# A change to a kernel

A Trainium2 kernel in Tile for eight cores. Each change is traced through the code before it is run; then its result is given, and at the end why.

## The inputs

From the reference program:

~~~python
D_MODEL = 2048
BATCH = 1
SEQ = 256
DEPTH = 2
N_MIXERS = 2
N_CONV_LAYERS = (DEPTH + 1) // 2
N_RWKV_LAYERS = DEPTH // 2
CONV_WIDTH = 3
HEAD_SIZE = 64
N_HEADS = D_MODEL // HEAD_SIZE
D_DECAY_LORA = 96
D_AAA_LORA = 96
D_GATE_LORA = 256
D_FF = 5632
RMS_EPS = 1e-6
GN_EPS = 64e-5
L2_EPS = 1e-12
kernel_name = "hybrid_shortconv_rwkv7_convffn"
_first_inputs = setup_float32
_narrow_inputs = setup_float32
~~~

The reference program's inputs, by name, type and shape, before any split over the cores:

~~~text
x: bfloat16 [1, 256, 2048]
norm_g: bfloat16 [2, 4, 2048]
sc_w_in: bfloat16 [1, 2048, 6144]
sc_conv: bfloat16 [1, 3, 2048]
sc_w_out: bfloat16 [1, 2048, 2048]
rw_mu: bfloat16 [1, 6, 2048]
rw_wr: bfloat16 [1, 2048, 2048]
rw_wk: bfloat16 [1, 2048, 2048]
rw_wv: bfloat16 [1, 2048, 2048]
rw_wo: bfloat16 [1, 2048, 2048]
rw_w0: bfloat16 [1, 2048]
rw_w1: bfloat16 [1, 2048, 96]
rw_w2: bfloat16 [1, 96, 2048]
rw_a0: bfloat16 [1, 2048]
rw_a1: bfloat16 [1, 2048, 96]
rw_a2: bfloat16 [1, 96, 2048]
rw_g1: bfloat16 [1, 2048, 256]
rw_g2: bfloat16 [1, 256, 2048]
rw_kk: bfloat16 [1, 2048]
rw_ka: bfloat16 [1, 2048]
rw_rk: bfloat16 [1, 32, 64]
rw_gn_g: bfloat16 [1, 2048]
rw_gn_b: bfloat16 [1, 2048]
ffn_w_up: bfloat16 [2, 2048, 11264]
ffn_conv: bfloat16 [2, 3, 11264]
ffn_conv_b: bfloat16 [2, 11264]
ffn_w_down: bfloat16 [2, 5632, 2048]
~~~

## The kernel

This version passes the check below. Parts that the changes do not touch are left out, as marked.

~~~python
from concourse import mybir
import concourse.bass as bass
ALU = mybir.AluOpType
AF = mybir.ActivationFunctionType
BF = mybir.dt.bfloat16
F32 = mybir.dt.float32
I32 = mybir.dt.int32
AXX = mybir.AxisListType.X
G = [list(range(8))]
AX = ("core_a", "core_b", "hbm")
D = 2048
KD = 16
# ... lines 13 to 68 left out
class Eng:
    def __init__(self, plan, eng, name, lazy):
        self._p, self._e, self._n, self._lazy = plan, eng, name, lazy
    def __getattr__(self, f):
# ... lines 73 to 75 left out
        def call(*a, **k):
# ... lines 77 to 87 left out
            elif self._n == "DVE":
# ... lines 89 to 99 left out
def kernel(tc, ins, outs):
# ... lines 101 to 103 left out
    V, S, P, T = (Eng(plan, e, n, False) for e, n in engs)
    v, s_, p_, t_ = (Eng(plan, e, n, True) for e, n in engs)
# ... lines 106 to 109 left out
    with ExitStack() as es:
        const = es.enter_context(tc.sbuf_pool(name="const", bufs=1))
        wts = es.enter_context(tc.sbuf_pool(name="wts", bufs=1))
        acts = es.enter_context(tc.sbuf_pool(name="acts", bufs=1))
        ex = es.enter_context(tc.sbuf_pool(name="ex", bufs=2))
        wk = es.enter_context(tc.sbuf_pool(name="wk", bufs=2))
        sm = es.enter_context(tc.sbuf_pool(name="sm", bufs=2))
        dr = es.enter_context(tc.tile_pool(name="dr", bufs=1, space=bass.MemoryType.DRAM))
        pps = es.enter_context(tc.psum_pool(name="pps", bufs=1))
        rings = {}
        def ring(name, dt, n):
            t = pps.tile([128, 512 if dt == F32 else 1024], dt, tag=name, bufs=n, name=name)
# ... lines 122 to 125 left out
            q.append(k)
# ... lines 127 to 129 left out
        def abank(dt=F32, h=0):
            return ring(f"ax_{h}", dt, 1)
        def tbank(dt=F32):
            return ring("tx", dt, 2)
        ident = const.tile([128, 128], BF, name="ident")
        V.memset(ident[:], 1.0)
        P.affine_select(out=ident[:], in_=ident[:], pattern=[[-1, 128]], compare_op=ALU.is_equal, fill=0.0,
                        base=0, channel_multiplier=1)
        slots = {}
        def wtile(shape, dt, tag, name):
            t = wts.tile(shape, dt, tag=tag, name=name)
            k = plan.key(t[:])
            if tag in slots:
                plan.used[k] = plan.last.get(slots[tag], 0.0)
# ... lines 144 to 157 stand in the diff
        V.memset(vr4[:], 0.0)
        chain = []
        def wdma(dst, src, paced=True):
            i = nc.sync.dma_start(out=dst, in_=src)
            n = 2 * free_size(dst) * 128 / 330e3
            k = plan.key(dst)
            plan.dma = max(plan.dma, plan.used.get(k, 0.0)) + n
            plan.ready[k] = ("DMA", plan.dma + 2.0)
            if paced and len(chain) >= 3:
                tc.add_manual_dep(i.ins, chain[-3].name,
                                  mybir.DependencyInfo(mybir.DependencyClass.Sync, mybir.DependencyReason.DATA),
                                  reason="pace")
            chain.append(i.ins)
        def kp(ap):
            return ap.rearrange("(k p) c -> p k c", p=128)
        xpad = dr.tile([8, D], BF, name="xpad")
        zrow = ex.tile([1, D], BF, tag="big", bufs=5, name="zrow")
        V.memset(zrow[:], 0.0)
        vr5 = vrs[:6, 4, :]
        P.dma_start(out=vr5[:], in_=ins["sc_conv"][0].rearrange("t (m c) -> (t m) c", c=128))
        P.dma_start(out=xpad[0:1, :], in_=zrow[:])
        P.dma_start(out=xpad[1:8, :], in_=ins["x"][0, 15:127:16, :])
        for n, nm in enumerate(("rw_w0", "rw_a0", "rw_kk", "rw_ka", "rw_gn_g", "rw_gn_b")):
            P.dma_start(out=vr3[6 + 2 * n:8 + 2 * n, :], in_=ins[nm].rearrange("a (m c) -> (a m) c", c=128))
        P.dma_start(out=vr3[18:20, :], in_=ins["rw_rk"][0].rearrange("(m q) c -> m (q c)", q=2))
        vr2 = vrs[:96, 1, :]
        for g, (j0, n) in enumerate(((1, 1), (4, 2), (2, 1), (0, 1), (3, 1))):
            r0 = (0, 1, 3, 4, 5)[g] * 16
            P.dma_start(out=vr2[r0:r0 + 16 * n, :], in_=ins["rw_mu"][0, j0:j0 + n].rearrange("j (k c) -> (j k) c", c=128))
        Win = wtile([128, KD, 768], BF, "wA", "Win")
        for j in (1, 2, 0):
            for kh in range(2):
                wdma(Win[:, 8 * kh:8 * kh + 8, 256 * j:256 * j + 256],
                     kp(ins["sc_w_in"][0, 1024 * kh:1024 * kh + 1024, bass.ds(pid * 256 + 2048 * j, 256)]), False)
        Wout = wtile([128, 2, D], BF, "wo", "wout")
        wdma(Wout[:], kp(ins["sc_w_out"][0]), False)
        x17s = []
        for h in range(2):
            x17 = ex.tile([32, D], BF, tag="big", bufs=5, name="x17")
            x17s.append(x17)
            if h == 0:
                nc.sync.dma_start(out=x17[0:1, :], in_=xpad[bass.ds(pid, 1), :])
                nc.sync.dma_start(out=x17[1:17, :], in_=ins["x"][0, bass.ds(pid * 16, 16), :])
            else:
                nc.sync.dma_start(out=x17[0:17, :], in_=ins["x"][0, bass.ds(pid * 16 + 127, 17), :])
        fc = ins["ffn_conv"].rearrange("l t c -> (l t) c")
        fb = ins["ffn_conv_b"]
        small = []
        for gu in range(2):
            b0 = 48 * gu
            o = pid * FL + 5632 * gu
            for dst, src in ((vr4[b0:b0 + 30, :], fc[:, bass.ds(o, 640)].rearrange("a (m c) -> a m c", c=128)),
                             (vr4[30:36, 64 * gu:64 * gu + 64], fc[:, bass.ds(o + 640, 64)]),
                             (vr4[b0 + 36:b0 + 46, :], fb[:, bass.ds(o, 640)].rearrange("a (m c) -> a m c", c=128)),
                             (vr4[46:48, 64 * gu:64 * gu + 64], fb[:, bass.ds(o + 640, 64)])):
                small.append(lambda dst=dst, src=src: nc.sync.dma_start(out=dst, in_=src))
# ... lines 214 to 227 left out
            w = wtile([128, 6, D], BF, "wD", name)
# ... lines 229 to 254 left out
        P.affine_select(out=nup[:], in_=nup[:], pattern=[[1, 128]], compare_op=ALU.is_gt, fill=0.0,
                        base=0, channel_multiplier=-1)
        nlo = const.tile([128, 128], BF, name="nlo")
        P.memset(nlo[:], -1.0)
        P.affine_select(out=nlo[:], in_=nlo[:], pattern=[[-1, 128]], compare_op=ALU.is_gt, fill=0.0,
                        base=0, channel_multiplier=1)
        iup = const.tile([128, 128], BF, name="iup")
        P.memset(iup[:], 1.0)
        P.affine_select(out=iup[:], in_=iup[:], pattern=[[1, 128]], compare_op=ALU.is_ge, fill=0.0,
                        base=0, channel_multiplier=-1)
        m_dT = const.tile([128, 128], BF, name="m_dT")
        P.tensor_tensor(out=m_dT[:], in0=nup[:], in1=b8[:], op=ALU.mult)
        m_d = const.tile([128, 128], BF, name="m_d")
        P.tensor_tensor(out=m_d[:], in0=nlo[:], in1=b8[:], op=ALU.mult)
        m_l3 = const.tile([128, 128], BF, name="m_l3")
        P.tensor_tensor(out=m_l3[:], in0=nlo[:], in1=b32[:], op=ALU.mult)
        m_l2 = const.tile([128, 128], BF, name="m_l2")
        P.tensor_tensor(out=m_l2[:], in0=m_l3[:], in1=m_d[:], op=ALU.subtract)
        P.tensor_tensor(out=m_l3[:], in0=nlo[:], in1=m_l3[:], op=ALU.subtract)
        P.tensor_scalar(out=cenm[:], in0=b64[:], scalar1=-1.0 / 64, scalar2=None, op0=ALU.mult)
        P.tensor_tensor(out=cenm[:], in0=ident[:], in1=cenm[:], op=ALU.add)
        hind = const.tile([128, 2], BF, name="hind")
        V.tensor_copy(hind[:], b64[:, 0:128:64])
        def bc4(m):
            return m[:].unsqueeze(1).to_broadcast([128, 4, 128])
        def vec_T(rows, n, name):
            ps = abank(BF)
            T.transpose(ps[:, :n], rows[:n, :], ident[:n, :n])
            t = const.tile([128, n], F32, name=name)
            V.tensor_copy(t[:], ps[:, :n])
            return t
        RS = 0.375
        def rsqrt_g(src, pp, n, eps, op=ALU.add, pre=None, out=None):
            x = src
            if pre is not None or eps is not None:
                xt_ = sm.tile([128, n], F32, name="nx")
                x = xt_[:pp]
                if pre is not None:
                    yield v.tensor_scalar(out=x, in0=src, scalar1=pre, scalar2=eps, op0=ALU.mult, op1=op)
                else:
                    yield v.tensor_scalar(out=x, in0=src, scalar1=eps, scalar2=None, op0=op)
            y = sm.tile([128, n], F32, name="ny")
            yield v.tensor_scalar(out=y[:pp].bitcast(I32), in0=x.bitcast(I32), scalar1=-0.5, scalar2=float(0x5f3759df),
                                  op0=ALU.mult, op1=ALU.add)
            a = sm.tile([128, n], F32, name="na")
# ... lines 300 to 302 left out
            c = sm.tile([128, n], F32, name="nb")
            yield v.scalar_tensor_tensor(out=c[:pp], in0=b[:pp], scalar=-10.0 / 3, in1=b[:pp], op0=ALU.add, op1=ALU.mult)
            if out is not None:
                dst, view = out
                yield v.scalar_tensor_tensor(out=dst, in0=view(c[:pp]), scalar=5.0, in1=view(y[:pp]), op0=ALU.add, op1=ALU.mult)
                return dst
            y2 = sm.tile([128, n], F32, name="ny2")
            yield v.scalar_tensor_tensor(out=y2[:pp], in0=c[:pp], scalar=5.0, in1=y[:pp], op0=ALU.add, op1=ALU.mult)
            return y2
        def now(g):
            try:
                while True:
                    next(g).emit()
            except StopIteration as e:
# ... lines 317 to 360 stand in the diff
            return W["fv"][:, c:c + 1]
        def fbias(l, gu, i):
# ... lines 363 to 381 stand in the diff
        def after(h, g):
            later(2 + h, g)
        def sider(h):
            while True:
                yield lambda: bool(side[h])
                yield from side[h].pop(0)
                done[h] += 1
        def settled(h, left=0):
            return lambda: added[h] - done[h] <= left
        def coll(h, sends):
            with tc.collective(replica_groups=G, shared_outs=[d[:] for d, _, _, _ in sends], sems=len(sends),
                               stream=f"s{h}") as cc:
                for (d, s, kind, pat), sem in zip(sends, cc.sems):
                    inc = cc.remote_dma_broadcast_einops(d[:], s[:], remote_sem=sem, **{kind: pat})
                    cc.wait_inc(sem, inc, acquire=[d[:]])
                    t = max(plan.ready.get(plan.key(s[:]), (0, 0.0))[1], plan.xch) + 0.5
                    plan.xch = t + free_size(d[:]) * 2 * 128 * 8 / 8 / 350e3
                    if plan.dma > t:
                        plan.xch += 1.8
                        plan.dma += 1.5
# ... lines 402 to 410 stand in the diff
            src = ex.tile([128, 8, KD, w], BF, name="a2s")
            def evac(mp, pv):
                a = pv.ap
                win = bass.AP(pv.tensor, pv.offset, [a[0], a[1], (16, 8), (1, w)])
                dst = src[:, :, 2 * mp:2 * mp + 2, :].rearrange("p s m t -> p m s t")
                if mp % 2:
                    yield s_.copy(dst, win)
                else:
                    yield v.tensor_copy(dst, win)
            for mp in range(8):
                yield settled(h, 1)
                ps = bank(h)
                pv = ps[:, :2 * n].rearrange("p (m t) -> p m t", t=n)
                for j in range(2):
                    m = 2 * mp + j
                    for k in range(nk):
                        yield t_.matmul(pv[:, j, :], lhsT=lhs(k, m), rhs=rhs(k), start=(k == 0), stop=(k == nk - 1))
                later(h, evac(mp, pv))
            yield settled(h)
            plan.bulk[h] = False
            rcv = ex.tile([128, 8, KD * w], BF, tag="big", bufs=5, name="a2r")
            coll(h, [(rcv, src[:].rearrange("p s m t -> p s (m t)"), "rearrange", "R p S f -> S p R f")])
            if hook:
                hook()
            ps = abank(h=h)
            for r in range(8):
                yield t_.matmul(ps[:, :KD * w], lhsT=ident[:], rhs=rcv[:, r, :], start=(r == 0), stop=(r == 7))
            return ps[:, :KD * w].rearrange("p (k t) -> p k t", t=w), w
        def stat(h, hp, w):
            sq = wk.tile([128, KD, 17], BF, name=f"sq{h}", bufs=1)
            yield s_.activation(out=sq[:, :, :w], in_=hp, func=AF.Square)
            st = abank(h=h)
            for k in range(KD):
                yield t_.matmul(st[:, :w], lhsT=ones_m[:], rhs=sq[:, k, :w], start=(k == 0), stop=False)
            yield t_.matmul(st[:, :w], lhsT=ones_m[:], rhs=epst[:, :w], start=False, stop=True)
            return (yield from rsqrt_g(st[:, :w], 128, w, None))
        def kb(g, w):
            return g.unsqueeze(2).to_broadcast([128, KD, w])
        def tb(g, w):
            return g.unsqueeze(1).to_broadcast([128, KD, w])
        def post(h, hp, w, g1, g2):
            xr = xres[h][:, :, 17 - w:17]
            hg = wk.tile([128, KD, 17], F32, tag="f1k", bufs=4, name="hg")[:, :, :w]
            yield v.tensor_tensor(out=hg, in0=hp, in1=kb(g1, w), op=ALU.mult)
            r1 = yield from stat(h, hp, w)
            yield v.tensor_tensor(out=hg, in0=hg, in1=tb(r1[:, :w], w), op=ALU.mult)
            yield v.tensor_tensor(out=xr, in0=xr, in1=hg, op=ALU.add)
            if g2 is None:
                return None
            xg = wk.tile([128, KD, 17], F32, tag="f1k", bufs=4, name="xg")[:, :, :w]
            yield v.tensor_tensor(out=xg, in0=xr, in1=kb(g2, w), op=ALU.mult)
            r2 = yield from stat(h, xr, w)
            ln = ex.tile([128, KD, 17], BF, name="ln")[:, :, :w]
            yield v.tensor_tensor(out=ln, in0=xg, in1=tb(r2[:, :w], w), op=ALU.mult)
            return ln
        def gather(h, ln, w):
            s = ex.tile([128, KD, 16], BF, name="ags")
            yield v.tensor_copy(s[:], ln[:, :, w - 16:w])
            d = ex.tile([128, 8, KD, 16], BF, tag="big", bufs=5, name="agd")
            coll(h, [(d[:].rearrange("p r k t -> p r (k t)"), s[:].rearrange("p k t -> p (k t)"), "repeat", "R p f -> S p R f")])
            return d
        ch = acts.tile([128, 2, 258], BF, tag="hp0", name="ch")
        V.memset(ch[:, :, 0:2], 0.0)
        gb = acts.tile([128, 2, 258], BF, tag="hp1", name="gb")
        V.memset(gb[:, :, 0:1], 0.0)
        def mixer0(h):
            t0 = 128 * h
            hold = {}
# ... lines 479 to 503 stand in the diff
                for m in range(2):
                    c = 256 * j + 128 * m
                    for k in range(KD):
# ... lines 507 to 516 stand in the diff
                z = wk.tile([128, 2, 130], BF, name="z", bufs=3)
                zz = z[:, :ng_]
                yield s_.copy(zz[:, :, 2:130], pv[:, :ng_])
                yield p_.tensor_copy(zz[:, :, 0:2], zc[:, i, :ng_])
                yield p_.tensor_copy(zc[:, i, :ng_], zz[:, :, 128:130])
                u = []
                for gu in range(ng_):
                    t1 = wk.tile([128, 128], F32, tag="u", bufs=6, name=f"u{gu}")
                    yield s_.activation(out=t1[:], in_=pv[:, gu, :], func=AF.Identity, bias=fbias(l, gu, i), scale=fcol(l, gu, 2, i))
                    u.append(t1)
                after(h, arith(i, z, u, ng_))
            def arith(i, z, u, ng_):
                for tap in (1, 0):
                    for gu in range(ng_):
                        t1 = u[gu]
                        yield v.scalar_tensor_tensor(out=t1[:], in0=z[:, gu, tap:128 + tap], scalar=fcol(l, gu, tap, i),
                                                     in1=t1[:], op0=ALU.mult, op1=ALU.add)
                p = 128
                if i == 5:
                    p = 64
                    u1 = wk.tile([128, 128], F32, tag="u", bufs=6, name="u1")
                    yield s_.copy(u1[:64], u[0][64:128])
                    u.append(u1)
                th = wk.tile([128, 128], F32, tag="u", bufs=6, name="th")
                yield s_.activation(out=th[:p], in_=u[0][:p], func=AF.Tanh, scale=0.5)
                yield v.scalar_tensor_tensor(out=th[:p], in0=th[:p], scalar=1.0, in1=u[0][:p], op0=ALU.add, op1=ALU.mult)
                yield v.tensor_tensor(out=act[:p, i, ao + t0:ao + 128 + t0], in0=th[:p], in1=u[1][:p], op=ALU.mult)
            plan.bulk[h] = True
            for i in range(6):
                if i == 3:
                    mid()
                yield settled(h, 1)
                yield settled(2 + h, 1)
                ps = bank(h)
                pv = ps[:, :256].rearrange("p (m t) -> p m t", t=128)
                ng_ = 2 if i < 5 else 1
                for gu in range(ng_):
                    c = (FL + 64) * gu + 128 * i
                    for k in range(KD):
                        yield t_.matmul(pv[:, gu, :], lhsT=Wup[:, k, c:c + 128], rhs=xT[:, :, k, :],
                                        start=(k == 0), stop=(k == KD - 1))
                later(h, evac(i, pv, ng_))
# ... lines 559 to 566 stand in the diff
                return act[:, k, t0:t0 + 129] if halo else act[:, k, t0 + 2:t0 + 130]
            return (yield from out_proj(h, lhs, rhs, 6, halo))
        def zbuf():
            zc = acts.tile([128, 6, 2, 2], BF, name="zc")
            V.memset(zc[:], 0.0)
            a = acts.tile([128, 6, 260], BF, name="act")
            V.memset(a[:, :, 0:1], 0.0)
            V.memset(a[64:128, 5, :], 0.0)
            return zc, a
        def mixes(h, ln):
            xx = ex.tile([128, 256], BF, tag="mix", bufs=2, name="xx")
            x3 = xx[:].rearrange("p (k t) -> p k t", t=16)
            yield v.tensor_tensor(out=x3, in0=ln[:, :, 0:16], in1=ln[:, :, 1:17], op=ALU.subtract)
            def mix(j):
                o = ex.tile([128, KD, 16], BF, tag="mix1", bufs=6, name=f"mix{j}")
                m = W["mu"][:, j // 3, KD * (j % 3):KD * (j % 3) + KD]
                yield v.tensor_tensor(out=o[:], in0=x3, in1=m.unsqueeze(2).to_broadcast([128, KD, 16]), op=ALU.mult)
                yield v.tensor_tensor(out=o[:], in0=o[:], in1=ln[:, :, 1:17], op=ALU.add)
                return o
            res = {}
            def send(nm, o):
                f = 64 if nm == "hd" else 256
                d = ex.tile([128, 8, f // 16, 16], BF, tag=("hd" if nm == "hd" else "big"), bufs=(2 if nm == "hd" else 5), name=nm)
                coll(h, [(d[:].rearrange("p r k t -> p r (k t)"), o[:].rearrange("p k t -> p (k t)"), "repeat", "R p f -> S p R f")])
                res[nm] = d
            send("kd", (yield from mix(3)))
            ps = abank(h=h)
            hs = ex.tile([128, 4, 16], BF, name="hs")
            pv = ps[:, :64].rearrange("p (j t) -> p j t", t=16)
            yield v.memset(hs[96:128, 0:2, :], 0.0)
            for a, (c0, n0) in enumerate(((0, 96), (96, 96), (192, 256))):
                src = yield from mix(a)
                for j in range(max(1, n0 // 128)):
                    c, n = c0 + 128 * j, min(n0, 128)
                    for k in range(KD):
                        yield t_.matmul(pv[:n, a + j, :], lhsT=W["W1"][:, k, c:c + n], rhs=src[:, k, :], start=(k == 0), stop=(k == KD - 1))
            mr = yield from mix(4)
            yield s_.activation(out=hs[:96, 0, :], in_=pv[:96, 0, :], func=AF.Tanh)
            yield s_.copy(hs[:96, 1, :], pv[:96, 1, :])
            gt = wk.tile([128, 2, 16], F32, name="gt")
            yield s_.activation(out=gt[:], in_=pv[:, 2:4, :], func=AF.Tanh, scale=0.5)
            yield v.tensor_scalar(out=hs[:, 2:4, :], in0=gt[:], scalar1=0.5, scalar2=0.5, op0=ALU.mult, op1=ALU.add)
            send("hd", hs)
            send("rd", mr)
            send("vd", (yield from mix(5)))
            return [res[n] for n in ("hd", "kd", "rd", "vd")]
        st8 = {}
        hpad = []
        def make_hpad():
            for h in range(2):
                hpad.append([])
                for n, nm in enumerate(("atp", "rtp")):
                    t = acts.tile([128, 2, 2, 128], BF, tag=f"hp{2 * h + n}", name=f"{nm}{h}")
                    for e in range(2):
                        P.memset(t[64 - 64 * e:128 - 64 * e, e], 0.0)
                    hpad[h].append(t)
        def rwkv(h, hd, kd, rd, vd):
# ... lines 624 to 630 left out
            def lora2(parts):
                ps = bank(h)
                pv = ps[:, :256].rearrange("p (m t) -> p m t", t=128)
                for m in range(2):
                    for n, (w, p, j) in enumerate(parts):
                        yield t_.matmul(pv[:, m, :], lhsT=w[:p, 128 * m:128 * m + 128], rhs=hd[:p, :, j, :], start=(n == 0), stop=(n == len(parts) - 1))
                return pv
            def t2(name, dt=BF, n=128):
                if dt == F32:
                    return wk.tile([128, 2, n], dt, tag="f1k", bufs=4, name=name)
                return wk.tile([128, 2, n], dt, name=name, bufs=(2 if name in ("bt", "kt", "gs", "bv", "vT") else 1))
            kps = yield from proj(W["krv"][:, 0], kd)
            ku, sq, kr = t2("ku"), t2("ksq"), t2("kr")
            for m in range(2):
                yield s_.activation(out=sq[:, m, :], in_=kps[:, m, :], func=AF.Square, scale=cv[:, 10 + m:11 + m])
            yield v.tensor_copy(kr[:], kps)
            for m in range(2):
                yield v.tensor_scalar(out=ku[:, m, :], in0=kr[:, m, :], scalar1=cv[:, 24 + m:25 + m], scalar2=None, op0=ALU.mult)
            sps = abank(h=h)
            for m in range(2):
                yield t_.matmul(sps[:, 2 * m:2 * m + 2], lhsT=sq[:, m, :], rhs=hind[:], start=True, stop=True)
            rb = wk.tile([128, 4, 64], BF, name="rb", bufs=1)
            yield from rsqrt_g(sps[:, 0:4], 128, 4, 1e-24, op=ALU.max, out=(rb[:], lambda z: z.unsqueeze(2).to_broadcast([128, 4, 64])))
            nps = abank(h=h)
            npv = nps[:, :256].rearrange("p (m t) -> p m t", t=128)
            for m in range(2):
                yield t_.matmul(npv[:, m, :], lhsT=rb[:, 2 * m:2 * m + 2, :].rearrange("p a b -> p (a b)"), rhs=ident[:], start=True, stop=True)
# ... lines 658 to 661 left out
            for m in range(2):
                yield s_.activation(out=tw[:, m, :], in_=wps[:, m, :], func=AF.Tanh, bias=cvh[:, 0 + m:1 + m], scale=0.5)
            ld = t2("ld", F32)
            yield v.tensor_scalar(out=ld[:], in0=tw[:], scalar1=0.5 * DEC, scalar2=0.5 * DEC, op0=ALU.mult, op1=ALU.add)
            cl = t2("cl", F32, 129)
            yield v.memset(cl[:, :, 0:1], 0.0)
            for m in range(2):
                yield v.tensor_tensor_scan(out=cl[:, m, 1:129], data0=onesf[:].to_broadcast([128, 128]), data1=ld[:, m, :], initial=0.0, op0=ALU.mult, op1=ALU.add)
            ncm = sm.tile([128, 2], F32, name="ncm")
            yield v.tensor_scalar(out=ncm[:].unsqueeze(2), in0=cl[:, :, 64:65], scalar1=-1.0, scalar2=None, op0=ALU.mult)
            ep, en = t2(f"ep{h}", BF, 129), t2("en", BF, 129)
            for m in range(2):
                yield s_.activation(out=ep[:, m, :], in_=cl[:, m, :], func=AF.Exp, bias=ncm[:, m:m + 1])
                yield s_.activation(out=en[:, m, :], in_=cl[:, m, :], func=AF.Exp, bias=cl[:, m, 64:65], scale=-1.0)
            aps = yield from lora2([(W2a, 96, 1)])
            ta = t2("ta", F32)
            for m in range(2):
                yield s_.activation(out=ta[:, m, :], in_=aps[:, m, :], func=AF.Tanh, bias=cvh[:, 2 + m:3 + m], scale=0.5)
            av = t2("av")
            yield v.tensor_scalar(out=av[:], in0=ta[:], scalar1=0.5, scalar2=0.5, op0=ALU.mult, op1=ALU.add)
            kf = t2("kf")
            for m in range(2):
                yield v.tensor_scalar(out=kf[:, m, :], in0=ta[:, m, :], scalar1=cvh[:, 6 + m:7 + m], scalar2=ka1[:, m:m + 1], op0=ALU.mult, op1=ALU.add)
            gps = yield from lora2([(W2g[:, 0, :], 128, 2), (W2g[:, 1, :], 128, 3)])
            gs = t2("gs")
            later(h, iter([s_.copy(gs[:], gps)]))
            yield settled(h)
            k2 = t2("k2")
# ... lines 690 to 695 stand in the diff
            atp, rtp = hpad[h]
            for e in range(2):
                b = 64 * e
                yield v.tensor_tensor(out=atp[b:b + 64, e], in0=kn[b:b + 64], in1=ep[b:b + 64, :, 0:128], op=ALU.mult)
            ba = t2("ba")
            yield v.tensor_tensor(out=ba[:], in0=kn[:], in1=av[:], op=ALU.mult)
            yield v.tensor_tensor(out=bt[:], in0=ba[:], in1=en[:, :, 1:129], op=ALU.mult)
            yield v.tensor_tensor(out=kt[:], in0=k2[:], in1=en[:, :, 1:129], op=ALU.mult)
# ... lines 704 to 707 left out
            for m in range(2):
                yield v.scalar_tensor_tensor(out=rk[:, m, :], in0=rps[:, m, :], scalar=cv[:, 18 + m:19 + m], in1=k2[:, m, :], op0=ALU.mult, op1=ALU.mult)
            def heads(lhs, pad, aside=False):
                ps = abank(h=h) if aside else tbank()
                pv = ps[:].rearrange("p (q t) -> p q t", t=128)
                for m in range(2):
                    yield t_.matmul(pv[:, 2 * m:2 * m + 2, :], lhsT=lhs[:, m, :], rhs=pad[:, :, m, :], start=True, stop=True)
                return pv
            def heads_t(pad, rhs):
                ps = tbank()
                pv = ps[:].rearrange("p (q t) -> p q t", t=128)
                for q in range(4):
                    yield t_.matmul(pv[:, q, :], lhsT=pad[:, q % 2, q // 2, :], rhs=rhs[:, q // 2, :], start=True, stop=True)
# ... lines 721 to 725 left out
            def late_mask(lhs, pad, m, name):
                pv = yield from heads(lhs, pad, True)
                t = t4(name)
                yield s_.copy(t[:], pv)
                yield p_.tensor_tensor(out=t[:], in0=t[:], in1=bc4(m), op=ALU.mult)
            if h == 1:
                yield lambda: "yA" in ev_
# ... lines 733 to 736 left out
            yield s_.copy(L3[:], p2)
# ... lines 738 to 741 left out
            yield v.tensor_tensor(out=i1[:], in0=DT[:], in1=bc4(ident), op=ALU.add)
# ... lines 743 to 746 left out
            def ev(name, *terms):
                t = t4(name)
                turn[0] += 1
                for g in range(2):
                    ps = bank(h) if turn[0] % 2 else tbank()
# ... lines 752 to 798 left out
            def mmv(terms):
                ps = abank(h=h)
# ... lines 801 to 832 left out
            if h == 0:
# ... lines 834 to 838 left out
                yield s_.copy(bk[:].rearrange("p a m c -> p (a m c)"), pst[:, :512])
                sp_ = bank(h)
                spv = sp_[:, :256].rearrange("p (m e c) -> p m e c", m=2, e=2)
                for m in range(2):
                    yield t_.matmul(spv[:, m], lhsT=bk[:, 0, m, :], rhs=U[:, 2 * m:2 * m + 2, :], start=True, stop=False)
                    yield t_.matmul(spv[:, m], lhsT=bk[:, 1, m, :], rhs=vt[:, 2 * m:2 * m + 2, :], start=False, stop=True)
                ssb = wk.tile([128, 2, 64], F32, name="ssb", bufs=1)
                for e in range(2):
                    yield v.tensor_copy(ssb[64 * e:64 * e + 64], spv[64 * e:64 * e + 64, :, e, :])
                st8["S"] = (ssb, ep)
                ev_.add("S")
            ysq = wk.tile([128, 4, 64], F32, tag="f1k", bufs=4, name="ysq")
            yield s_.activation(out=ysq[:], in_=yp, func=AF.Square, scale=0.125)
            s2 = sm.tile([128, 4], F32, name="s2")
            yield v.tensor_reduce(out=s2[:], in_=ysq[:], axis=AXX, op=ALU.add)
            yr = yield from rsqrt_g(s2[:], 128, 4, 64e-5)
            yn = wk.tile([128, 4, 64], BF, name="yn", bufs=1)
            yield v.tensor_tensor(out=yn[:], in0=yp, in1=yr[:, :4].unsqueeze(2).to_broadcast([128, 4, 64]), op=ALU.mult)
            pst = abank(BF, h)
            for m in range(2):
                yield t_.transpose(pst[:, 128 * m:128 * m + 128], yn[:, 2 * m:2 * m + 2, :].rearrange("p a c -> p (a c)"), ident[:])
            gy = t2("gy")
            yo = t2("yo", F32)
            for m in range(2):
                yield v.scalar_tensor_tensor(out=yo[:, m, :], in0=pst[:, 128 * m:128 * m + 128], scalar=cv[:, 14 + m:15 + m], in1=bv[:, m, :],
                                       op0=ALU.mult, op1=ALU.add)
            yield v.tensor_tensor(out=gy[:], in0=yo[:], in1=gs[:], op=ALU.mult)
            return (yield from out_proj(h, lambda k, m: W["Wo"][:, k, 128 * m:128 * m + 128], lambda k: gy[:, k, :], 2, False))
        ev_ = set()
        W = {}
        def load_l0():
            W["Wd0"] = load_down(0, "wD")
            w1 = wtile([128, KD, 448], BF, "w1", "W1")
            wdma(w1[:, :, 0:96], kp(ins["rw_w1"][0]))
            wdma(w1[:, :, 96:192], kp(ins["rw_a1"][0]))
            wdma(w1[:, :, 192:448], kp(ins["rw_g1"][0]))
            W["W1"] = w1
            wdma(W2w[:], ins["rw_w2"][0])
            wdma(W2a[:], ins["rw_a2"][0])
            wdma(W2g[:], kp(ins["rw_g2"][0]))
            wkrv = wtile([128, 3, KD, 256], BF, "wA", "wkrv")
            for j, nm in enumerate(("rw_wk", "rw_wr", "rw_wv")):
                for q in range(2):
                    wdma(wkrv[:, j, 8 * q:8 * q + 8, :], kp(ins[nm][0, 1024 * q:1024 * q + 1024, :]))
            W["krv"] = wkrv
            load_wo()
            W["z0"] = zbuf()
            make_hpad()
            ev_.add("l0")
        def get_mid(l, w):
            if ("mid", l) not in W:
                W["mid", l] = mid_up(w)
            return W["mid", l]
        def load_wo():
            wo = wtile([128, 2, D], BF, "wo", "wo")
# ... lines 894 to 901 stand in the diff
            ev_.add("wo")
        W2w = wts.tile([96, 256], BF, name="w2w")
        W2a = wts.tile([96, 256], BF, name="w2a")
        W2g = wts.tile([128, 2, 256], BF, name="w2g")
        onesf = const.tile([128, 1], F32, name="onesf")
        V.memset(onesf[:], 1.0)
        rkt = [acts.tile([128, 4, 128], BF, name=f"rkt{i}") for i in range(10)]
        def half(h):
            hp, w = yield from mixer0(h)
            ln = yield from post(h, hp, w, gvec(0, 1), gvec(0, 2))
            ev_.add(("mx", h))
            xT = yield from gather(h, ln, 17)
            yield "l0"
            if h == 1:
                yield "up00"
# ... lines 917 to 925 stand in the diff
            hp, w = yield from rwkv(h, *m)
            ln = yield from post(h, hp, w, gvec(1, 1), gvec(1, 2))
            xT = yield from gather(h, ln, 16)
            yield "wo"
            if h == 1:
                yield "up10"
# ... lines 932 to 937 stand in the diff
            if h == 1:
                yield "outA"
            if h == 0:
                W["ot"] = ex.tile([128, 1024], BF, tag="a2s", name="ot")
                W["od"] = wtile([128, 8, 1024], BF, "wA", "od")
            od, ot = W["od"], W["ot"]
            s = ex.tile([128, KD, 16], BF, name="ags")
            yield v.tensor_copy(s[:], xres[h][:, :, 1:17])
            sends = []
            for q in range(2):
                p0 = 32 * (2 * h + q)
                ps = abank(BF, h)
                for k in range(8):
                    yield t_.transpose(ps[:16, 128 * k:128 * k + 128], s[:, 8 * q + k, :], ident[:])
                yield (v.tensor_copy if q else s_.copy)(ot[p0:p0 + 16], ps[:16, :])
                sends.append((od[p0:p0 + 16], ot[p0:p0 + 16], "repeat", "R p f -> S p R f"))
# ... lines 954 to 957 left out
            ev_.add("out" + "AB"[h])
        def merge(gens):
            st = [[g, None, h] for h, g in gens]
            def step(x):
                try:
                    x[1] = next(x[0])
                except StopIteration:
                    x[1] = None
            for x in st:
                step(x)
            while True:
# ... lines 969 to 975 stand in the diff
                    elif callable(o):
                        if not o():
                            continue
                        t = -1.0
                    elif o is None:
                        continue
                    else:
                        t = plan.start(o) + (0.1 if plan.bulk[x[2]] else 0.0)
                    if best is None or t < best[0]:
                        best = (t, x)
                if best is None:
                    break
                x = best[1]
                if isinstance(x[1], Op):
                    x[1].emit()
# ... lines 991 to 994 stand in the diff
~~~

## The check

Each version is built for the chip and then run in the instruction-level simulator with its race detector on. The run must end, and the outputs must be finite and agree with the reference within bounds. A version can fail by a data race, a semaphore race, a deadlock, NaN or inf, wrong values, a read of memory that it has not written, or a refusal by the build. The simulator fills memory that was never written with NaN and refuses most reads of bytes that still belong to an earlier tile. Tile gives a tile its slot at its first write; tiles of one tag take their slots in the order in which the code first writes them, while other ready work may be reordered; a deadlock over slots is found when the kernel is built.

## Change 1, to the kernel above

~~~diff
--- before.py
+++ after.py
@@ -144,14 +144,14 @@
             slots[tag] = k
             return t
         early = wtile([128, 6, D], BF, "wD", "early")
+        vrs = ex.tile([128, 6, 128], BF, tag="big", bufs=5, name="vrs")
+        vr1 = vrs[:128, 0, :]
+        nc.sync.dma_start(out=vr1[:], in_=ins["norm_g"].rearrange("l j (k c) -> (l j k) c", c=128))
         xtok = []
         for h in range(2):
             t = early[:, 2 + h, :]
             nc.sync.dma_start(out=t, in_=ins["x"][0, 128 * h:128 * h + 128, :])
             xtok.append(t)
-        vrs = ex.tile([128, 6, 128], BF, tag="big", bufs=5, name="vrs")
-        vr1 = vrs[:128, 0, :]
-        P.dma_start(out=vr1[:], in_=ins["norm_g"].rearrange("l j (k c) -> (l j k) c", c=128))
         vr3 = vrs[:32, 2, :]
         V.memset(vr3[:], 0.0)
         vr4 = vrs[:128, 3, :]
@@ -317,44 +317,61 @@
                 return e.value
         def rsqrt(*a, **k):
             return now(rsqrt_g(*a, **k))
-        ng = vec_T(vr1, 128, "ng")
-        V.tensor_scalar(out=ng[:], in0=ng[:], scalar1=RS, scalar2=None, op0=ALU.mult)
+        ng = const.tile([128, 128], F32, name="ng")
+        ngp = abank(BF)
+        T.transpose(ngp[:, :128], vr1, ident[:])
+        V.tensor_scalar(out=ng[:], in0=ngp[:, :128], scalar1=RS, scalar2=None, op0=ALU.mult)
         def gvec(l, j):
             return ng[:, (l * 4 + j) * 16:(l * 4 + j) * 16 + 16]
-        xT0 = []
+        xT0, rB = [], []
         for h in range(2):
-            junk = early[:, 4 + h, :]
-            ss = sm.tile([128, 1], F32, name="ss0")
-            S.activation(out=junk, in_=xtok[h], func=AF.Square, accum_out=ss[:])
-            r = rsqrt(ss[:], 128, 1, 1e-6, pre=1.0 / D)
-            xn = junk
-            V.tensor_scalar(out=xn, in0=xtok[h], scalar1=r[:], scalar2=None, op0=ALU.mult)
             xt = early[:, h, :].rearrange("p (k t) -> p k t", t=128)
             for q in range(2):
                 ps = bank(q, BF)
                 pv = ps[:].rearrange("p (k t) -> p k t", t=128)
                 for k in range(8):
-                    T.transpose(pv[:, k, :], xn[:, (8 * q + k) * 128:(8 * q + k + 1) * 128], ident[:])
-                V.tensor_tensor(out=xt[:, 8 * q:8 * q + 8, :], in0=pv,
-                                in1=gvec(0, 0)[:, 8 * q:8 * q + 8].unsqueeze(2).to_broadcast([128, 8, 128]),
-                                op=ALU.mult)
+                    T.transpose(pv[:, k, :], xtok[h][:, (8 * q + k) * 128:(8 * q + k + 1) * 128], ident[:])
+                if q == 0 or h == 1:
+                    V.tensor_tensor(out=xt[:, 8 * q:8 * q + 8, :], in0=pv,
+                                    in1=gvec(0, 0)[:, 8 * q:8 * q + 8].unsqueeze(2).to_broadcast([128, 8, 128]),
+                                    op=ALU.mult)
+                else:
+                    for k in range(8):
+                        S.activation(out=xt[:, 8 * q + k, :], in_=pv[:, k, :], func=AF.Copy, scale=gvec(0, 0)[:, 8 * q + k:8 * q + k + 1])
             xT0.append(xt)
+        onesq = ex.tile([128, 128], F32, tag="mix1", bufs=6, name="onesq")
+        V.memset(onesq[:], 1.0)
+        for h in range(2):
+            ss = sm.tile([128, 1], F32, name="ss0")
+            S.activation(out=early[:, 4 + h, :], in_=xtok[h], func=AF.Square, accum_out=ss[:])
+            r = rsqrt(ss[:], 128, 1, 1e-6, pre=1.0 / D)
+            dg = ex.tile([128, 128], F32, tag="mix1", bufs=6, name="dg")
+            V.tensor_scalar(out=dg[:], in0=ident[:], scalar1=r[:], scalar2=None, op0=ALU.mult)
+            ps = abank(h=h)
+            T.matmul(ps[:, :128], lhsT=onesq[:], rhs=dg[:], start=True, stop=True)
+            rb_ = [ex.tile([128, 128], F32, tag="mix1", bufs=6, name=f"rB{n}") for n in range(2)]
+            S.copy(rb_[0][:], ps[:, :128])
+            S.activation(out=rb_[1][:], in_=ps[:, :128], func=AF.Square)
+            rB.append(rb_)
         cv = const.tile([128, 32], F32, name="cv")
         cvh = const.tile([128, 8], F32, name="cvh")
         ka1 = const.tile([128, 2], F32, name="ka1")
         def make_cv():
             ps = abank(BF)
-            T.transpose(ps[:, :32], vr3[:], ident[:32, :32])
-            V.tensor_copy(cv[:], ps[:, :32])
-            V.tensor_scalar(out=cv[:, 24:26], in0=cv[:, 10:12], scalar1=RS, scalar2=None, op0=ALU.mult)
-            V.tensor_scalar(out=cv[:, 14:16], in0=cv[:, 14:16], scalar1=RS, scalar2=None, op0=ALU.mult)
-            V.tensor_scalar(out=cvh[:], in0=cv[:, 6:14], scalar1=0.5, scalar2=None, op0=ALU.mult)
-            V.tensor_scalar(out=ka1[:], in0=cvh[:, 6:8], scalar1=-1.0, scalar2=1.0, op0=ALU.mult, op1=ALU.add)
+            yield t_.transpose(ps[:, :32], vr3[:], ident[:32, :32])
+            yield v.tensor_copy(cv[:], ps[:, :32])
+            yield v.tensor_scalar(out=cv[:, 24:26], in0=cv[:, 10:12], scalar1=RS, scalar2=None, op0=ALU.mult)
+            yield v.tensor_scalar(out=cv[:, 14:16], in0=cv[:, 14:16], scalar1=RS, scalar2=None, op0=ALU.mult)
+            yield v.tensor_scalar(out=cvh[:], in0=cv[:, 6:14], scalar1=0.5, scalar2=None, op0=ALU.mult)
+            yield v.tensor_scalar(out=ka1[:], in0=cvh[:, 6:8], scalar1=-1.0, scalar2=1.0, op0=ALU.mult, op1=ALU.add)
         def make_fv():
-            fv = vec_T(vr4, 96, "fv")
-            V.tensor_scalar(out=fv[:, 48:96], in0=fv[:, 48:96], scalar1=0.5, scalar2=None, op0=ALU.mult)
+            ps = abank(BF)
+            yield t_.transpose(ps[:, :96], vr4[:96, :], ident[:96, :96])
+            fv = const.tile([128, 96], F32, name="fv")
+            yield v.tensor_copy(fv[:], ps[:, :96])
+            yield v.tensor_scalar(out=fv[:, 48:96], in0=fv[:, 48:96], scalar1=0.5, scalar2=None, op0=ALU.mult)
             for c0, cn in ((30, 6), (46, 2)):
-                V.tensor_scalar(out=fv[64:128, c0:c0 + cn], in0=fv[64:128, c0:c0 + cn], scalar1=0.5, scalar2=None, op0=ALU.mult)
+                yield v.tensor_scalar(out=fv[64:128, c0:c0 + cn], in0=fv[64:128, c0:c0 + cn], scalar1=0.5, scalar2=None, op0=ALU.mult)
             W["fv"] = fv
         def fcol(l, gu, tap, i):
             c = 48 * gu + ((l * 3 + tap) * 5 + i if i < 5 else 30 + l * 3 + tap)
@@ -363,19 +380,17 @@
             c = 48 * gu + (36 + l * 5 + i if i < 5 else 46 + l)
             return W["fv"][:, c:c + 1]
         Wup0 = load_up(0)
-        xres = []
+        xres = [acts.tile([128, KD, 17], F32, name=f"xres{h}") for h in range(2)]
         def make_xres():
             for h in range(2):
                 x17 = x17s[h]
                 ps = abank(BF)
                 pv = ps[:, :288].rearrange("p (k t) -> p k t", t=18)
                 for k in range(KD):
-                    T.transpose(pv[:, k, 0:17], x17[:17, 128 * k:128 * k + 128], ident[:17, :17])
-                xr = acts.tile([128, KD, 17], F32, name=f"xres{h}")
-                V.tensor_copy(xr[:], pv[:, :, 0:17])
-                xres.append(xr)
-        side = [[], [], [], []]
-        added, done = [0] * 4, [0] * 4
+                    yield t_.transpose(pv[:, k, 0:17], x17[:17, 128 * k:128 * k + 128], ident[:17, :17])
+                yield v.tensor_copy(xres[h][:], pv[:, :, 0:17])
+        side = [[], [], [], [], []]
+        added, done = [0] * 5, [0] * 5
         def later(h, g):
             side[h].append(g)
             added[h] += 1
@@ -402,9 +417,9 @@
                     plan.ready[plan.key(d[:])] = ("X", plan.xch + 0.6)
         def make_mu():
             ps = abank(BF)
-            T.transpose(ps[:, :96], vr2[:], ident[:96, :96])
+            yield t_.transpose(ps[:, :96], vr2[:], ident[:96, :96])
             mu = const.tile([128, 2, 48], BF, name="mu")
-            V.tensor_copy(mu[:].rearrange("p a b -> p (a b)"), ps[:, :96])
+            yield v.tensor_copy(mu[:].rearrange("p a b -> p (a b)"), ps[:, :96])
             W["mu"] = mu
         def out_proj(h, lhs, rhs, nk, halo, hook=None, lat=4.0):
             n, w = (129, 17) if halo else (128, 16)
@@ -479,25 +494,31 @@
             def evac(j, pv):
                 if j == 1:
                     cs = hold["c"] = wk.tile([128, 2, 128], F32, tag="f1k", bufs=4, name="cs")
-                    yield s_.copy(cs[:], pv)
+                    yield v.tensor_tensor(out=cs[:], in0=pv, in1=rB[h][1][:].unsqueeze(1).to_broadcast([128, 2, 128]), op=ALU.mult)
                     return
                 if j == 2:
                     yield v.tensor_tensor(out=ch[:, :, 2 + t0:130 + t0], in0=pv, in1=hold["c"][:], op=ALU.mult)
                     if h == 0:
                         W["c0"] = vec_T(vr5, 6, "c0")
                     c0 = W["c0"]
+                    t1 = hold["t"] = wk.tile([128, 2, 128], F32, tag="f1k", bufs=4, name="ct")
                     for m in range(2):
-                        t1 = hold[m] = wk.tile([128, 128], F32, tag="u", bufs=6, name="ct")
-                        yield v.tensor_scalar(out=t1[:], in0=ch[:, m, 2 + t0:130 + t0], scalar1=c0[:, 4 + m:5 + m], scalar2=None, op0=ALU.mult)
+                        yield s_.activation(out=t1[:, m], in_=ch[:, m, 2 + t0:130 + t0], func=AF.Copy, scale=c0[:, 4 + m:5 + m])
                     for tap in (1, 0):
                         for m in range(2):
-                            t1 = hold[m]
-                            yield v.scalar_tensor_tensor(out=t1[:], in0=ch[:, m, tap + t0:128 + tap + t0], scalar=c0[:, 2 * tap + m:2 * tap + m + 1],
-                                                         in1=t1[:], op0=ALU.mult, op1=ALU.add)
+                            yield v.scalar_tensor_tensor(out=t1[:, m], in0=ch[:, m, tap + t0:128 + tap + t0], scalar=c0[:, 2 * tap + m:2 * tap + m + 1],
+                                                         in1=t1[:, m], op0=ALU.mult, op1=ALU.add)
+                    yield v.tensor_tensor(out=t1[:], in0=t1[:], in1=rB[h][0][:].unsqueeze(1).to_broadcast([128, 2, 128]), op=ALU.mult)
                     return
-                for m in range(2):
-                    yield v.tensor_tensor(out=gb[:, m, 1 + t0:129 + t0], in0=pv[:, m, :], in1=hold[m][:], op=ALU.mult)
+                yield v.tensor_tensor(out=gb[:, :, 1 + t0:129 + t0], in0=pv, in1=hold["t"][:], op=ALU.mult)
             for j in (1, 2, 0):
+                if h == 1:
+                    yield ("in", 0, j)
+                elif j != 1:
+                    yield ("in", 1, 1 if j == 2 else 2)
+                else:
+                    for g_ in (make_xres, make_fv, make_cv, make_mu):
+                        later(4, g_())
                 yield settled(h, 1)
                 ps = bank(h)
                 pv = ps[:, :256].rearrange("p (m t) -> p m t", t=128)
@@ -507,10 +528,11 @@
                         yield t_.matmul(pv[:, m, :], lhsT=Win[:, k, c:c + 128], rhs=xT0[h][:, k, :],
                                         start=(k == 0), stop=(k == KD - 1))
                 later(h, evac(j, pv))
+                ev_.add(("in", h, j))
             yield settled(h)
             return (yield from out_proj(h, lambda k, m: Wout[:, k, 128 * m:128 * m + 128], lambda k: gb[:, k, t0:t0 + 129], 2, True,
-                                        (lambda: (make_cv(), make_fv(), make_mu(), make_xres())) if h == 0 else load_l0))
-        def ffn(l, h, Wup, mid, Wd, xT, zc, act, halo, after_up=None):
+                                        None))
+        def ffn(l, h, Wup, mid, Wd, xT, zc, act, halo):
             t0 = 128 * h
             ao = 1 if halo else 2
             def evac(i, pv, ng_):
@@ -559,8 +581,6 @@
             ev_.add(f"up{l}{h}")
             yield settled(h)
             yield settled(2 + h)
-            if after_up:
-                after_up()
             def lhs(k, m):
                 return Wd[:, k, 128 * m:128 * m + 128]
             def rhs(k):
@@ -690,6 +710,7 @@
             yield v.tensor_tensor(out=k2[:], in0=kr[:], in1=kf[:], op=ALU.mult)
             rps = yield from proj(W["krv"][:, 1], rd)
             vps = yield from proj(W["krv"][:, 2], vd)
+            ev_.add(("vd", h))
             vT = t2("vT")
             yield s_.copy(vT[:], vps)
             bt, kt = t2("bt"), t2("kt")
@@ -894,8 +915,15 @@
             for q in range(2):
                 wdma(wo[:, q, :], ins["rw_wo"][0, 128 * q:128 * q + 128, :])
             W["Wo"] = wo
-        def load_l1():
+        def loads():
+            yield ("mx", 0)
+            yield ("mx", 1)
+            load_l0()
+            yield "up01"
+            yield ("vd", 0)
             W["up1"] = load_up(1)
+            yield "ffn0B"
+            load_d1()
         def load_d1():
             W["Wd1"] = load_down(1, "wD")
             W["z1"] = zbuf()
@@ -917,9 +945,7 @@
                 yield settled(0)
                 yield settled(2)
             z0, a0 = W["z0"]
-            hp, w = yield from ffn(0, h, Wup0, lambda: get_mid(0, Wup0), W["Wd0"], xT, z0, a0, True, load_l1 if h == 1 else None)
-            if h == 1:
-                load_d1()
+            hp, w = yield from ffn(0, h, Wup0, lambda: get_mid(0, Wup0), W["Wd0"], xT, z0, a0, True)
             ev_.add("ffn0" + "AB"[h])
             ln = yield from post(h, hp, w, gvec(0, 3), gvec(1, 0))
             m = yield from mixes(h, ln)
@@ -932,6 +958,7 @@
                 yield settled(0)
                 yield settled(2)
             z1, a1 = W["z1"]
+            yield "ffn0B"
             hp, w = yield from ffn(1, h, W["up1"], lambda: get_mid(1, W["up1"]), W["Wd1"], xT, z1, a1, False)
             ev_.add("ffn1" + "AB"[h])
             yield from post(h, hp, w, gvec(1, 3), None)
@@ -969,7 +996,7 @@
                 best = None
                 for x in st:
                     o = x[1]
-                    if isinstance(o, str):
+                    if isinstance(o, (str, tuple)):
                         if o not in ev_:
                             continue
                         t = -1.0
@@ -991,4 +1018,4 @@
                 step(x)
             assert st[0][1] is None and st[3][1] is None, [x[1] for x in st]
         with tc.manual_schedule(engines={ET.PE, ET.Activation, ET.DVE, ET.SP}):
-            merge([(0, half(0)), (0, sider(0)), (0, sider(2)), (1, half(1)), (1, sider(1)), (1, sider(3))])
+            merge([(0, half(0)), (0, sider(0)), (0, sider(2)), (1, half(1)), (1, sider(1)), (1, sider(3)), (0, sider(4)), (1, loads())])
~~~

### Trace

1. The hunks in order.
   - Setup: `vrs` (tag `big`, 5 slots) gets its first write before the `x` loads, and `vr1` moves from the Pool queue to the SP queue.
   - Norm prologue: `ng` is scaled straight out of PSUM. `xT0` holds x·g without r. `onesq`, `dg` and `rB` are new in tag `mix1` (6 slots), with an fp32 matmul into `abank(h=h)`.
   - `make_cv`, `make_fv`, `make_xres` and `make_mu` become lazy generators on a new list `side[4]`; `xres` is allocated early.
   - `mixer0`: `rB` multiplies, `ct` moves to `f1k`, and `("in", h, j)` events are added.
   - The `out_proj` hook and `after_up` go; `loads()` takes over `load_l0`, `load_up(1)` and `load_d1`.
   - `merge` accepts tuples and two more streams.

2. Algebra of the norm. `gvec(0, 0)` still carries `RS`, and the old factor per projection was x·r·g. Now each projection lacks one r per token. At j=1, `cs` = pv·`rB[h][1]` = pv·r², so `ch` = pv(j=2)·`cs` holds both missing factors at each token. The taps then act on correct `ch` values, halo included. `t1` is multiplied by `rB[h][0]` = r, and j=0 multiplies pv by it. All three factors are present, and for the right token.

3. Is `rB` r along the free axis? `dg` = ident·r[p] is a diagonal, and `onesq.T @ dg` puts r[t] in column t of every partition. Operands are fp32 in SBUF and the output is 128 fp32 columns, 512 bytes of one bank. `S.copy` and the Square read PSUM into SBUF fp32. Everything is written before it is read.

4. `mix1` slots. First writes go `onesq`, `dg`, `rB0`, `rB1`, `dg`, `rB0`, `rB1`: seven tiles on six slots, 512 bytes each, equal to `KD`·16 bf16. The seventh finds the first `dg` dead, since its matmul is earlier. tiles of `mixes(0)` come next, and all six slots are free for them once both halves' `rB` are dead. Could half 0 reach `mixes` before half 1's mixer has read them? Half 0 waits at `yield "l0"`; `loads()` waits for `("mx", 0)` and `("mx", 1)` before `load_l0()`. The latter event follows half 1's `post`, so all `rB` reads are emitted by then.

5. `f1k` slots. The writes are `cs` h0, `cs` h1, `ct` h0, `ct` h1: four. `hg` is fifth; both `cs` are dead after the j=2 products. 1024 bytes against `hg`'s 16·17·4 = 1088, so the slot size holds.

6. Operand legality. `gb` takes pv (PSUM) and `hold["t"]` (SBUF), one PSUM input. `AF.Copy` takes a `[128,1]` scale, a pointer operand that the Trainium skill (ScalarE: Activation LUTs) allows for ACTIVATE. Outputs go to SBUF. The q=0/q=1 split puts DVE and ACT on `bank(0)` and `bank(1)`, which Tile's dependencies order.

7. `("in", h, j)` order. The chain is h0 j1, h1 j1, h0 j2, h1 j2, h0 j0, h1 j0: half 0 at j=2 waits for `("in", 1, 1)` and at j=0 for `("in", 1, 2)`; half 1 waits for `("in", 0, j)`. No cycle. `W["c0"]` is made in half 0's j=2 evacuation, whose matmuls precede half 1's; the order of the two evacuations rests on the planner's start times.

8. `side[4]` and `post`. Does `post(0)` read `xres[0]` before `make_xres` writes it? No event orders them. `merge` emits the operation with the least `plan.start`. Half 0 must first pass `coll`, after which its identity matmul reads `rcv`, planned at `plan.xch + 0.6`, well after PE is free. The side transposes have inputs loaded earlier, so they start at PE's free time and go first. Half 1's work wins ties against them but is finite, and it also ends in a collective. The write therefore comes first on the printed cost model, though only by time. The same holds for `W["fv"]`, `W["mu"]` and `cv`, used later still.

9. `ax_0`, one slot. `make_xres` opens `abank(BF)` and yields between 16 transposes and the copy. If half 0's `vec_T(vr5, 6, "c0")` is issued between the first transpose and the copy, its transpose waits for the slot on PE while the remaining transposes stand behind it: a deadlock. Can that happen? `vec_T` is called after the j=2 product of half 0. Two cases exist. If PE waits for `Win` before j=1, the side list runs in that gap: about 32 transposes of tens of ns, two copies, three small groups. If PE is saturated, `half(0)` and `half(1)` stand before `sider(4)` and win every tie through `t < best[0]`, so the side list has not written `ax_0` and `c0` takes the slot first. A partial state needs a gap ending inside a group, with PE then saturated up to the product. The planner's start function and ring lines are left out, so this cannot be excluded, but no printed line forces it.

10. The same bank at `out_proj`'s identity matmul of half 0: step 8's gap lets the side list finish first.

11. `big` slots. `vrs`, `zrow`, two `x17`, `a2r` of h0: five. `a2r` of h1 takes `zrow`'s slot, free after its DMA. The gather's `agd` comes after `post(0)`, by which time `a2r` h0 has been read, and `x17` and `vrs` too under step 8. No shortage closes on itself.

12. `loads()`. `load_l0` after both `mx` events reuses `wA`, `hp0`, `hp1` after the mixers' reads. `load_up(1)` follows `"up01"`, so `Wup0`'s readers are emitted. `("vd", 0)` needs `rwkv(0)`, which needs only weights that `load_l0` loads. `load_d1` follows `"ffn0B"`, so `wD`, `zc` and `act` have their last reads emitted.

13. `z1, a1 = W["z1"]` precedes the new `yield "ffn0B"`. Could the name be missing? Half 0 gets there only after all of `rwkv(0)`, `post` and `gather`; half 1's `ffn0` competes from `"up00"` on, and the removed code had the same distance. `loads()` resumes at t = -1 once `"ffn0B"` is set. `W["up1"]` is set earlier in the same generator. The event `"wo"`, which `load_d1` adds last and both halves wait for before this line, closes this.

14. `merge`: `st[0]` and `st[3]` are still the halves, and `added` and `done` have five entries. `Op` is left out; the tuple test harms it only if `Op` is itself a tuple, which nothing printed shows.

15. Weighing: no printed line leads to a certain fault. The riskiest new access is the shared `ax_0` bank between `sider(4)` and `vec_T`, closed by tie order in `merge` and by the collective gap, with a deadlock as the residual possibility; next is `post` reading `xres` on planned time alone. The forecast is that it passes.

Verdict before the run: it passes the check (chance of passing: 64 in 100).

### Result

The version deadlocked.

~~~text
concourse.bass_interp.DeadlockException: Deadlock detected!
Tile atp0_925 (needed by I-926, InstMemset from kernel.py::60) is waiting for a slot of tag 'hp0' of pool 'acts' (bufs=1); all of that tag's slots are held by ch_326.
Tile rtp0_928 (needed by I-929, InstMemset from kernel.py::60) is waiting for a slot of tag 'hp1' of pool 'acts' (bufs=1); all of that tag's slots are held by gb_328.
Tile ax_0_478 (needed by I-479, InstMatmult from kernel.py::60) is waiting for a slot of tag 'ax_0' (without tag= or offset=, a tile's tag is its name) of pool 'pps' (bufs=1); all of that tag's slots are held by ax_0_366.
Tile wD_895 (needed by I-896, InstDMACopy from kernel.py::161) is waiting for a slot of tag 'wD' (without tag= or offset=, a tile's tag is its name) of pool 'wts' (bufs=1); all of that tag's slots are held by early_122.
If the tiles on a line above must be live at the same time, raise bufs= for their tag or give some of them another tag.
Core 0, ins I-481, InstTensorCopy from kernel.py::60 deadlocked waiting for instruction I-479, InstMatmult from kernel.py::60 to complete in instruction I-481
Core 0, ins I-483, InstMatmult from kernel.py::60 deadlocked waiting for instruction I-479, InstMatmult from kernel.py::60 to start in instruction I-483
Core 0, ins I-491, InstActivation from kernel.py::60 deadlocked waiting for instruction I-481, InstTensorCopy from kernels/tile_own_aa581a53
~~~

## Trying a fix

Step 9 of the trace found this deadlock. I-479 and I-481 fit `vec_T(vr5, 6, "c0")`; its tile `ax_0_478` waits for `ax_0_366`, likely opened by `make_xres` and half emitted when `vec_T` issues. The repair tried here finishes `side[4]` first, and holds half 1's `W["c0"]` read until it exists.

~~~diff
--- before.py
+++ after.py
@@ -500,5 +500,9 @@
                     yield v.tensor_tensor(out=ch[:, :, 2 + t0:130 + t0], in0=pv, in1=hold["c"][:], op=ALU.mult)
                     if h == 0:
+                        yield settled(4)
                         W["c0"] = vec_T(vr5, 6, "c0")
+                        ev_.add("c0")
+                    else:
+                        yield "c0"
                     c0 = W["c0"]
                     t1 = hold["t"] = wk.tile([128, 2, 128], F32, tag="f1k", bufs=4, name="ct")
~~~

All four side generators are emitted before `vec_T` takes `ax_0`, and half 0's later banks follow its evacuation, so none meets a partial group; `post` now also follows `make_xres`. The new waits form no printed cycle: `side[4]` needs neither half, and half 1 waits only for half 0's j=2 evacuation. The `hp0`, `hp1` and `wD` waits should clear. What remains is a second fault the deadlock hid, such as a race or a later slot shortage. Chance of passing: 77 in 100.

The patched version passed the check.

The pass confirms that with `side[4]` finished before `vec_T`, the `ax_0` cycle and the waits on `hp0`, `hp1` and `wD` are gone; the patched version was not run on a chip. It does not prove which group held the bank, nor the `"c0"` event by itself. The patch cures the fault. It gives up overlap of the side groups with the taps of both halves. `z1, a1 = W["z1"]` still stands before `yield "ffn0B"`, but the event `"wo"` orders it after `load_d1`.

## Why change 1 failed

An open holder of a one-slot tag must not need instructions that are ordered behind the next claimant's. The one slot comes from `abank`, which calls `ring(f"ax_{h}", dt, 1)`, and the order from `manual_schedule`. Here `vec_T` was issued while a group of `side[4]` was open, so the rest of that group, its transposes or at least its copy, stood behind `vec_T`'s own on PE or DVE. In the kernel before the change, the eager `make_*` calls opened and closed their banks without interruption, so `vec_T` could not meet an open group.

On a chip. The build stops while the instructions are being ordered, so no program exists and nothing reaches a chip.

The trace in hindsight. Step 9 named the exact cycle and then dropped it: "A partial state needs a gap ending inside a group ... no printed line forces it". Its two cases, list finished or list not begun, assumed that a gap is as long as the list. `merge` compares one operation at a time, so a group may start in one gap and stay open. Nor does any tie order govern `vec_T`: it is emitted inside `step(x)`. No event in `mixer0` required `side[4]` to be between groups before `c0`, which the printed code shows.

Step 15 repeated the mistake by counting tie order as a closing line. Step 8 spoke of "the printed cost model", but `plan.start` is not printed, as step 9 itself says. Step 10 closed the same bank for `out_proj` on planned time alone, which is no closure either. In the patched version `settled(4)` orders that bank, and the write of `xres` before `post`, by an event condition. The patched version also makes half 1 wait for `"c0"`, whose order step 7 left to planned start times. The order of `z1` in step 13, by the event `"wo"`, is unchanged. The seven `mix1` tiles and five `big` tiles recount correctly.

To carry over. When eager helpers become generators in a merged manual schedule, list every other user of their one-slot PSUM tag, especially eager calls made inside another generator, and give them an ordering event or a separate tag, or emit each group whole. Planned start times do not keep a group from being left open.
